# A change to a kernel

A Trainium2 kernel in raw Bass. Each change is traced through the code before it is run; then its result is given, and at the end why.

## The inputs

From the reference program:

~~~python
D_MODEL = 1024
BATCH = 1
SEQ = 256
DEPTH = 2
DEC_BATCH = 8
DEC_SEQ = 1
PAST_LEN = 1024
PAGE_SIZE = 128
HEAD_DIM = 64
MOBA_HEADS = 8
NSA_HEADS = 8
NSA_KV_HEADS = 2
NSA_GROUP = NSA_HEADS // NSA_KV_HEADS
ATTN_HEADS = MOBA_HEADS + NSA_HEADS
MOBA_BLOCK = 256
MOBA_TOPK = 3
CMP_BLOCK = 32
CMP_HIDDEN = 2 * HEAD_DIM
SEL_BLOCK = 64
SEL_TOPK = 16
WINDOW = 512
WIN_QBLOCK = 128
Q_CHUNK = 16
NUM_BUCKETS = 32
MAX_DISTANCE = 128
S5_GROUP_CH = 16
S5_GROUPS = D_MODEL // S5_GROUP_CH
S5_STATE = 64
DT_MIN = 0.001
DT_MAX = 0.1
D_FF = 4 * D_MODEL
N_ATTN_LAYERS = (DEPTH + 1) // 2
N_SSM_LAYERS = DEPTH // 2
MOBA_W = MOBA_HEADS * HEAD_DIM
NSA_Q_W = NSA_HEADS * HEAD_DIM
NSA_KV_W = NSA_KV_HEADS * HEAD_DIM
IN_COLS = 3 * MOBA_W + NSA_Q_W + 6 * NSA_KV_W + 3 * NSA_HEADS
SCALE = HEAD_DIM ** -0.5
EPS = 1e-6
kernel_name = "moba_nsa_s5_hybrid_step"
~~~

The reference program's inputs, by name, type and shape:

~~~text
x_prompt: float32 [1, 256, 1024]
x_sample: float32 [8, 1, 1024]
cache_moba_kv: float32 [1, 80, 128, 2, 8, 64]
cache_nsa_kv: float32 [1, 80, 128, 4, 2, 64]
state_nsa_win: float32 [1, 8, 512, 2, 2, 64]
state_s5: float32 [1, 8, 2, 64, 64]
page_table: int32 [8, 8]
c_prompt: float32 [1, 1024]
c_sample: float32 [8, 1024]
rel_bias: float32 [32, 16]
attn_norm_g: float32 [1, 1024]
attn_ada_w: float32 [1, 1024, 3072]
attn_ada_b: float32 [1, 3072]
attn_w_in: float32 [1, 1024, 2840]
attn_qk_g: float32 [1, 6, 64]
nsa_cmp_pos: float32 [1, 2, 32, 64]
nsa_cmp_w1: float32 [1, 2, 2048, 128]
nsa_cmp_w2: float32 [1, 2, 128, 64]
attn_w_out: float32 [1, 1024, 1024]
ssm_norm_g: float32 [1, 1024]
ssm_ada_w: float32 [1, 1024, 3072]
ssm_ada_b: float32 [1, 3072]
s5_a_re: float32 [1, 64, 64]
s5_a_im: float32 [1, 64, 64]
s5_log_dt: float32 [1, 64]
s5_b_re: float32 [1, 64, 64, 16]
s5_b_im: float32 [1, 64, 64, 16]
s5_c_re: float32 [1, 64, 16, 64]
s5_c_im: float32 [1, 64, 16, 64]
s5_d: float32 [1, 1024]
s5_w_glu: float32 [1, 1024, 2048]
mlp_norm_g: float32 [2, 1024]
mlp_ada_w: float32 [2, 1024, 3072]
mlp_ada_b: float32 [2, 3072]
mlp_w1: float32 [2, 1024, 4096]
mlp_w2: float32 [2, 4096, 1024]
~~~

## The kernel

This version passes the check below. Parts that the changes do not touch are left out, as marked.

~~~python
from contextlib import ExitStack
import concourse.bass as bass
from concourse import mybir
F32 = mybir.dt.float32
I32 = mybir.dt.int32
ALU = mybir.AluOpType
ACT = mybir.ActivationFunctionType
AX = mybir.AxisListType.X
DS = bass.DynSlice
P = 128
D = 1024
KC = D // P
TP, TS = 256, 8
T = TP + TS
PAST, PAGE = 1024, 128
PAGES = PAST // PAGE
# ... lines 17 to 20 left out
MQ, MK, MV, NQ, KCMP, VCMP, KSEL, VSEL, KWIN, VWIN, GATE = 0, 512, 1024, 1536, 2048, 2176, 2304, 2432, 2560, 2688, 2816
SCALE = HD ** -0.5
EPS = 1e-6
NEG = -1e30
CMP = 32
SEG = 128
NT = 32
# ... lines 28 to 35 stand in the diff
ROUND = 12582912.0
def at(ap, *dims):
    return bass.AP(tensor=ap.tensor, offset=ap.offset, ap=[list(ap.ap[0])] + [list(d) for d in dims])
SLOTS = 4
SEQ = dict(ada0=0, cmp=6, w_in=8, ada1=14, ada2=20, cmp_p=26, ada3=28, w_out=34)
MLP_START = 36
# ... lines 42 to 48 left out
KVS = 8
KV_CMP, KV_MK, KV_MV, KV_SK, KV_WK, KV_SV, KV_WV, KV_END = 0, 32, 96, 160, 176, 184, 200, 208
# ... lines 51 to 55 left out
class Signals:
    def __init__(self, sem):
        self.small_loaded = sem("small_loaded")
        self.x_loaded = sem("x_loaded")
        self.s5_rows_loaded = sem("s5_rows_loaded")
        self.s5_loaded = sem("s5_loaded")
        self.ones_made = sem("ones_made")
# ... lines 63 to 65 left out
        self.small_tr = sem("small_tr")
        self.small_ev = sem("small_ev")
        self.bias_mm = sem("bias_mm")
# ... lines 69 to 72 left out
        self.x_tr = sem("x_tr")
        self.x_ev = sem("x_ev")
        self.sq_ready = sem("sq_ready")
# ... lines 76 to 98 left out
        self.pb_mm = sem("pb_mm")
        self.pb_ev = sem("pb_ev")
# ... lines 101 to 168 left out
        self.ada_row = sem("ada_row")
        self.ada_tr = sem("ada_tr")
        self.c_loaded = sem("c_loaded")
# ... lines 172 to 183 left out
def program(nc, I, O):
    scratch = nc.dram_tensor("toeplitz_rows", [16, 384], F32).ap()
    with ExitStack() as ctx:
# ... lines 187 to 190 left out
        xT = sb("xT", [P, KC, T])
        hT = sb("hT", [P, KC, T])
        sq = sb("sq", [P, KC, T])
        ring = sb("ring", [P, SLOTS, 4096])
        ones = sb("ones", [P, P])
        cst = sb("cst", [P, C_ALL])
        mods = sb("mods", [P, 4, 24, 9])
        vT = sb("vT", [P, 136])
        cT = sb("cT", [P, KC, 32])
        ident = cst[:, C_ID:C_ID + 128]
# ... lines 201 to 204 left out
        def take(n, rows=P):
            a = arena[0:rows, used[0]:used[0] + n]
            used[0] += n
            return a
        z = take(2 * IN_COLS).rearrange("p (t c) -> p t c", t=2)
        zs = take(IN_COLS, TS)
        kv = take(KVS * 512).rearrange("p (s c) -> p s c", s=KVS)
        pbuf = take(2304)
        qb = take(8 * 512).rearrange("p (b c) -> p b c", b=8)
        bias = take(8 * 256).rearrange("p (h k) -> p h k", h=8)
        kvc = take(512)
        qkT = take(2048)
        qkg = take(384).rearrange("p (i d) -> p i d", i=6)
        spt = take(1536)
        biasP, biasC, biasO, biasCP = take(128), take(8), take(16, 8), take(128)
        s_win, own = take(256), take(192, 8)
        m1, mx, diag, lsum, lrec = take(64), take(1, 64), take(64, 64), take(64), take(1)
        gcol, gtmp = take(3, 64), take(24, 64)
        ss, sss, gates, gates_s = take(56), take(28, 8), take(48), take(24, 8)
        posT, pbias, w2c = take(32), take(2), take(128)
        kvp, kpd, kcTp, s_cs, s_cp = take(256, 8), take(256, 8), take(16), take(64), take(128)
        nmin, lrow, wrow = take(8), take(8), take(8)
        ssc, cw, m16, l16, s4 = take(8), take(16), take(16), take(16), take(256, 8)
        pcT = take(512, 8)
        dm, gt = take(8), take(8)
        assert used[0] <= ARENA, used[0]
        onehot = arena[0:33, 0:OH_ALL]
        xrow = [qb[:, 0:2, :].rearrange("p b c -> p (b c)"), qb[:, 2:4, :].rearrange("p b c -> p (b c)"),
                qb[0:TS, 4:6, :].rearrange("p b c -> p (b c)")]
        rel = qb[0:33, 6, 0:16]
# ... lines 235 to 241 stand in the diff
        zs_part = qkT[:, 0:1024].rearrange("p (i c) -> p i c", i=2)
        hs32 = pbuf[:, 2048:2304].rearrange("p (k b) -> p k b", k=KC)
        pairs = arena[:, 0:8192]
        p_pairs = kvc
        sp_, pT = spt[:, 0:768], spt[:, 768:1536]
# ... lines 247 to 251 left out
        actT = take(32 * T).rearrange("p (f t) -> p f t", f=32)
        BT = take(LAG * 2048).rearrange("p (e r k n) -> p e r k n", e=4, r=2, k=8)
        cosT = take(NT * STEPS).rearrange("p (e k t) -> p e k t", e=4, k=8)
        sinT = take(NT * STEPS).rearrange("p (e k t) -> p e k t", e=4, k=8)
        decT = take(NT * STEPS).rearrange("p (e k t) -> p e k t", e=4, k=8)
        h0 = take(512).rearrange("p (b r q) -> p b r q", b=8, r=2)
        xs5 = take(512).rearrange("p (b r q) -> p b r q", b=8, r=2)
        st = take(24 * 32).rearrange("p (i q) -> p i q", i=24)
        work = take(4096)
# ... lines 261 to 263 left out
        CT = upper.rearrange("p (m r k c) -> p m r k c", m=LAG, r=2, k=8)
# ... lines 265 to 277 left out
        U = [sqf[:, c:c + 1024].rearrange("p (k e t) -> p k e t", k=4, e=4) for c in (1024, 0)]
        yT = sq
# ... lines 280 to 283 left out
        sig = arena[:, 2112:2112 + 2 * T].rearrange("p (i t) -> p i t", i=2)
        glu = arena[:, 2640:2640 + 2 * T].rearrange("p (i t) -> p i t", i=2)
        psum = ctx.enter_context(nc.psum_tensor("psum", [P, 8, 512], F32))
        bank = [psum[:, i, :] for i in range(8)]
        N = Signals(sem)
# ... lines 289 to 293 left out
        def pages_at(first, n):
            _, values = nc.values_load_multi_w_load_instructions(pt[0:1, DS(first, n)], [mybir.EngineType.SP], min_val=0, max_val=POOL - 1)
            return [DS(v, 1) for v in values]
        @block.sync
        def _(sp):
# ... lines 299 to 306 stand in the diff
                (vecA[72:96, :], I["mlp_ada_b"][1].rearrange("(r c) -> r c", c=P)),
                (vecA[96:104, :], I["attn_norm_g"].rearrange("a (r c) -> (a r) c", c=P)),
                (vecA[104:112, :], I["ssm_norm_g"].rearrange("a (r c) -> (a r) c", c=P)),
                (vecA[112:120, :], I["s5_d"].rearrange("a (r c) -> (a r) c", c=P)),
                (vecB, I["mlp_norm_g"].rearrange("a (r c) -> (a r) c", c=P)),
                (posrow, I["nsa_cmp_pos"][0].rearrange("a (i e) d -> (a i) (e d)", e=2)),
                (w2c.rearrange("p (a d) -> p a d", a=2), I["nsa_cmp_w2"][0].rearrange("a h d -> h a d")),
                (qkg, I["attn_qk_g"][0].partition_broadcast(P)),
            ]
# ... lines 316 to 325 stand in the diff
                with sp.Fori(0, TS) as r:
                    found = runs(r)
                    for j in range(KVS):
                        sp.wait_ge(kv_free[j], r + first // KVS + 1)
                        sp.dma_start(kv[:, j, :], moba[found[j], :, col:col + 512].rearrange("n p c -> (n p) c")
                                     ).then_inc(kv_full[j], 16)
            def nsa_units(first, col):
                with sp.Fori(0, 2) as r:
                    for u in range(KVS):
                        if u % 2 == 0:
                            found = pages_at(r * 32 + u * 4, 8)
                        sp.wait_ge(kv_free[u], r + first // KVS + 1)
                        for g in range(4):
                            sp.dma_start(kv[:, u, g * P:(g + 1) * P],
                                         nsa[found[4 * (u % 2) + g], :, col:col + P].rearrange("n p c -> (n p) c")
                                         ).then_inc(kv_full[u], 16)
            def window_units(first, which):
                for b in range(TS):
                    sp.wait_ge(kv_free[b], first // KVS + 1)
                    sp.dma_start(kv[:, b, :].rearrange("p (t c) -> p t c", t=4),
                                 I["state_nsa_win"][0, b, :, which].rearrange("(t p) k d -> p t (k d)", p=P)
                                 ).then_inc(kv_full[b], 16)
            def cmp_units(r):
                for u in range(KVS):
                    if u % 4 == 0:
                        found = pages_at(r * 16 + u * 2, 8)
                    sp.wait_ge(kv_free[u], r + 1)
# ... lines 353 to 357 left out
            sp.wait_ge(N.bias_ev, 1)
            sp.dma_start(scratch, tz).then_inc(N.tz_stored, 16)
            sp.wait_ge(N.tz_stored, 16)
            toeplitz = [bass.AP(tensor=scratch.tensor, offset=h0_ * 384, ap=[[1, P], [384, 8], [1, 256]])
                        for h0_ in (0, 8)]
            sp.dma_start(bias, toeplitz[0]).then_inc(N.bias_back, 16)
# ... lines 364 to 370 left out
            sp.wait_ge(N.pr_log, 4)
            sp.dma_start(bias, toeplitz[1]).then_inc(N.bias_back, 16)
# ... lines 373 to 376 left out
            sp.wait_ge(N.x_ready, 1)
            sp.wait_ge(N.z_stored, 16 * 6)
# ... lines 379 to 391 left out
            for n, (dst, src) in enumerate(loads):
                sp.dma_start(dst, src).then_inc(N.s5_rows_loaded if n < 4 else N.s5_loaded, 16)
            sp.dma_start(O["win_sample"][0, :, 0:511].rearrange("b t a k d -> b (t a k d)"),
                         I["state_nsa_win"][0, :, 1:512].rearrange("b t a k d -> b (t a k d)")).then_inc(N.y_stored, 16)
            sp.wait_ge(N.fin_ev, 2)
            sp.dma_start(O["s5_prompt"][0, 0].rearrange("r (q j) n -> (r q) (j n)", j=2), finrow[0:64, 0, :]).then_inc(N.y_stored, 16)
            sp.dma_start(O["s5_sample"][0].rearrange("(a b) r (q j) n -> (b r q) a (j n)", b=2, j=2), finrow[:, 1:5, :]).then_inc(N.y_stored, 16)
            for t in range(3):
                sp.wait_ge(N.y_out_ev, 2 * (t + 1))
                dst = O["y_prompt"][0, t * P:(t + 1) * P, :] if t < 2 else O["y_sample"].rearrange("b t d -> (b t) d")
                sp.dma_start(dst, yrow[0:P if t < 2 else TS, t, :]).then_inc(N.y_stored, 16)
            sp.wait_ge(N.y_stored, 16 * 6)
        @block.gpsimd
        def _(pool):
            nc.gpsimd.memset(ones[:], 1.0).then_inc(N.ones_made, 1)
            nc.gpsimd.memset(cT[:], 0.0).then_inc(N.ones_made, 1)
# ... lines 408 to 438 left out
            def load_mlp(layer):
                base = PANEL["w1_%d" % layer]
                w1 = by_rows(I["mlp_w1"][layer])
                with pool.Fori(0, 4) as it:
                    for j in range(SLOTS):
                        pool.wait_ge(N.mm_done, it * 8 + mlp_done(base + j - SLOTS + 1))
                        pool.dma_start(panels[:, j, :].rearrange("p (k c) -> p k c", k=KC),
                                       w1[:, :, DS(it * 1024 + j * 256, 256)]).then_inc(mlp_full_at[j], 16)
# ... lines 447 to 454 left out
            for i in range(8):
                n = PANEL["glu"] + i
                pool.wait_ge(N.mm_done, mlp_done(n - SLOTS + 1))
                for half in range(2):
                    pool.dma_start(panels[:, n % SLOTS, :].rearrange("p (k z c) -> p k z c", k=KC, z=2)[:, :, half, :],
                                   by_rows(I["s5_w_glu"][0])[:, :, half * D + P * i:half * D + P * i + P]
# ... lines 461 to 469 left out
        def ada_row(i):
            return hT[:, 4 + 2 * (i % 2):6 + 2 * (i % 2), 0:TP]
        GROUPS = ((0, 16, 0), (NQ, 8, 16), (KSEL, 2, 24), (KWIN, 2, 26))
        S_GROUPS = ((MK, 8, 8),) + GROUPS[1:]
        GAINS = ((MQ, 8, 0), (MK, 8, 1), (NQ, 8, 2), (KSEL, 2, 4), (KWIN, 2, 5))
        ADA_SEQ = (SEQ["ada0"], SEQ["ada1"], SEQ["ada2"], SEQ["ada3"])
        GAIN_AT = (96, 120, 104, 128)
        @block.tensor
        def _(pe):
# ... lines 479 to 508 stand in the diff
                    pe.wait_ge(ring_full[seq % SLOTS], panel_full(seq))
                    if i >= 2:
                        pe.wait_ge(N.ada_row, 6 * n + i - 1)
                    for k in range(KC):
                        last = mm(mm_banks[i % 2][group(k), 0:512], cT[:, k, :], ring[:, seq % SLOTS, 512 * k:512 * k + 512],
                                  start=(k < 4), stop=(k >= 4))
                    last.then_inc(N.mm_done, 4)
                    if i:
                        turn_back(i - 1)
                    between(i)
                if end == 6:
                    turn_back(5)
            def squares_part(n, k):
                cols = TP if n else T
                pe.wait_ge(N.sq_ready, 8 * n + k + 1)
                last = mm(bank[6][:, 0:cols], ones[:], (hT if n == 3 else sq)[:, k, 0:cols], start=(k == 0), stop=(k == KC - 1),
                          skip_group_check=True)
                if k == KC - 1:
                    if n:
                        pe.wait_ge(N.x_ready, n)
                        for g in range(4):
                            rows = slice(32 * g, 32 * g + 32)
                            last = mm(bank[6][rows, TP:T], ones[:, rows], ss8, start=False, stop=True, skip_group_check=True)
                    last.then_inc(N.ssq_ready, 1)
# ... lines 533 to 535 left out
            def turn_unit(seq):
                pe.wait_ge(kv_full[seq % KVS], kv_full_value(seq))
                if seq >= 2:
                    pe.wait_ge(N.cmp_ev, seq - 1)
                    pe.wait_ge(N.cmp_odd, seq - 1)
                for x in range(4):
                    last = tr(bank[2 + seq % 2][:, P * x:P * x + P],
                              kv[:, seq % KVS, 256 * (x % 2) + P * (x // 2):256 * (x % 2) + P * (x // 2) + P])
                    if x == 0 and seq % (2 * KVS):
# ... lines 545 to 569 stand in the diff
                seq = SEQ["cmp"] + kind
# ... lines 571 to 578 stand in the diff
                    for seq in range(2 * KVS, 4 * KVS):
                        turn_unit(seq)
                pe.wait_ge(N.cmp_ev, 2 * KVS * (half + 1))
# ... lines 582 to 587 stand in the diff
                                  start=(i == 0), stop=(i == CMP // 2 - 1))
                        if kind == 0 and i == 0:
                            last.then_inc(kv_free[KVS - 1], 1)
                if half:
                    last.then_inc(N.mm_done, 8)
                else:
                    last.then_inc(N.cmp_mm, 1)
            def spread_q(col, banks):
                for b in range(TS):
                    if b >= 2:
                        pe.wait_ge(N.q_bc_ev, b - 1)
                    mm(banks[b % 2][:, 0:512], ident[0:TS, b:b + 1].to_broadcast([TS, P]), zs[:, col:col + 512],
# ... lines 600 to 602 left out
            pe.wait_ge(N.small_ev, 1)
            pe.wait_ge(N.padded_ready, 1)
            for p in range(6):
# ... lines 606 to 614 left out
                for t in range(2):
# ... lines 616 to 621 left out
                    if t == 0:
# ... lines 623 to 626 left out
                        mm(total[0:TS, 0:w], cst[:, C_SL:C_SL + TS], zs_part[:, p % 2, 0:w], start=True, stop=True).then_inc(N.zs_sum, 1)
# ... lines 628 to 643 left out
            mm(bank[5][0:64, 0:24], cst[0:8, C_GT:C_GT + 64], gates_s, start=True, stop=True).then_inc(N.small_tr, 1)
# ... lines 645 to 654 left out
            pe.wait_ge(N.ada_row, 6 * 2 + SLOTS)
# ... lines 656 to 669 left out
            def softmax_sums(br, last_dim, mine):
# ... lines 671 to 679 left out
                if br == 0:
                    for half in range(2):
                        for par in range(2):
                            rows, cols = slice(64 * half + 32 * par, 64 * half + 32 * par + 32), slice(32 * half, 32 * half + 32)
                            mm(l[rows, :], lsum[:, cols], ones[:, 0:1], start=True, stop=False)
                            last = mm(l[rows, :], mine[:, cols], ones[0:8, 0:1], start=False, stop=True)
# ... lines 686 to 691 left out
            def p_of(half, b4, pg):
                return pbuf[:, 1024 * half + 256 * b4 + 32 * pg:1024 * half + 256 * b4 + 32 * pg + 32]
            def moba_pv(r):
                for j in range(KVS):
                    seq, half, pg = KV_MV + KVS * r + j, j % 2, 4 * (r % 2) + j // 2
                    rows = slice(64 * half + 32 * (pg % 2), 64 * half + 32 * (pg % 2) + 32)
                    pe.wait_ge(kv_full[seq % KVS], kv_full_value(seq))
                    mm(bank[5][rows, 0:512], p_of(half, r // 2, pg), kv[:, seq % KVS, :],
                       start=(r == 0 and pg < 2), stop=(r == 7 and pg == 7)).then_inc(kv_free[seq % KVS], 1)
            pe.wait_ge(N.small_ev, 2)
            moba_pv(0)
            ada(2, bank[2:4], bank[6], first=SLOTS)
            for kind in range(2):
                seq = SEQ["cmp_p"] + kind
# ... lines 706 to 714 stand in the diff
                for half in range(2):
                    for h in range(KVH):
                        c = ((kind * 2 + half) * 2 + h) * 64
                        last = mm(bank[7][:, c:c + 64], hg[:, (kind * 2 + h) * 256 + P * half:(kind * 2 + h) * 256 + P * half + P],
                                  w2c[:, 64 * kind:64 * kind + 64], start=True, stop=True)
            for kind in range(2):
                for h in range(KVH):
                    c = 64 + (kind * 2 + h) * 64
                    last = mm(bank[4][0:8, c:c + 64], hg[:, 1024 + (kind * 2 + h) * 8:1032 + (kind * 2 + h) * 8],
                              w2c[:, 64 * kind:64 * kind + 64], start=True, stop=True)
            last.then_inc(N.cmp2_mm, 1)
            pe.wait_ge(N.kdup_ready, 1)
            for h in range(KVH):
                last = tr(bank[4][:, 384 + 8 * h:392 + 8 * h], kpd[:, P * h:P * h + P], 8)
            last.then_inc(N.kcp_tr, 1)
            def pair_scores(i):
                if i:
                    pe.wait_ge(N.pr_log, i)
                for pr in range(2):
                    if i < 4:
                        r = slice(64 * pr, 64 * pr + 64)
                        q = qkT[r, TP * i:TP * i + TP]
                        k = qkT[r, 1024 + TP * i:1024 + TP * i + TP]
# ... lines 738 to 745 left out
            def pair_rest(i):
# ... lines 747 to 758 left out
                if i >= 4:
# ... lines 760 to 765 left out
                    rows = slice(64 * (h % 2), 64 * (h % 2) + 64)
# ... lines 767 to 770 left out
                for pr in range(2):
                    if i < 4:
                        rows, v = slice(64 * pr, 64 * pr + 64), MV + 64 * (2 * i + pr)
# ... lines 774 to 812 left out
            def score_keys(n):
                pe.wait_ge(N.keys_ev, n + 1)
                for x in range(4):
                    i = 4 * n + x
                    b, out = (i // 8, bank[6][:, 8 * i:8 * i + 8]) if n < 16 else (n - 16, bank[1][:, 8 * i - 256:8 * i - 248])
                    for g in range(4):
                        rows = slice(32 * g, 32 * g + 32)
# ... lines 820 to 851 left out
            def pages_pv(br, mine, vcol, units, tiles):
                softmax_sums(br, m1, mine)
                for u in range(units[1] - units[0]):
                    seq = units[0] + u
                    pe.wait_ge(kv_full[seq % KVS], kv_full_value(seq))
                    for g in range(4):
                        b, pg = divmod(4 * u + g, tiles)
# ... lines 859 to 881 left out
            for i in range(2):
                seq = SEQ["w_out"] + i
                pe.wait_ge(ring_full[seq % SLOTS], panel_full(seq))
                for ch in range(4):
                    if i:
                        pe.wait_ge(N.out_free, ch + 1)
# ... lines 888 to 957 left out
            def c_turn():
                pe.wait_ge(N.s5_rows_ev, 1)
                pe.wait_ge(N.s5_loaded, 16 * (S5_LOADS - 4))
# ... lines 961 to 998 left out
            def states_in(half):
# ... lines 1000 to 1002 left out
                for kk in range(4):
                    for e in range(4):
                        for r in range(2):
                            c = TP * r + STEPS * kk
                            for g in range(4):
                                rows = slice(32 * g, 32 * g + 32)
# ... lines 1009 to 1013 left out
            def y_of(k):
                out = y_bank(k)
                for d in range(LAG - 1):
                    for e in range(4):
                        rows = slice(32 * e, 32 * e + 32)
# ... lines 1019 to 1032 left out
            for k in range(KC):
                for r in range(2):
                    for e in range(4):
                        c = 64 * k + 32 * r + 8 * e
                        for g in range(4):
                            rows = slice(32 * g, 32 * g + 32)
# ... lines 1039 to 1056 left out
            tr(bank[0][0:64, 0:P], xlast).then_inc(N.fin_tr, 1)
# ... lines 1058 to 1065 left out
            for n in range(8):
# ... lines 1067 to 1070 left out
                for zi in range(2):
                    b = 2 * (n % 3) + zi
                    for k in range(KC):
                        last = mm(bank[b][:, 0:T], panels[:, seq % SLOTS, 256 * k + P * zi:256 * k + P * zi + P],
                                  yT[:, k, :], start=(k == 0), stop=(k == KC - 1))
                    last.then_inc(N.mm_done, 1)
                if n:
                    squares_part(3, n - 1)
            squares_part(3, KC - 1)
# ... lines 1080 to 1082 left out
            for t in range(3):
                rows = P if t < 2 else TS
                for half in range(2):
                    for k in range(4):
                        last = tr(bank[2 * t + half][0:rows, P * k:P * k + P], xT[:, 4 * half + k, P * t:P * t + rows])
                    last.then_inc(N.y_tr, 1)
        @block.scalar
        def _(act):
            step = [0]
            def then(ins):
                step[0] += 1
# ... lines 1094 to 1104 stand in the diff
            def root(n):
                act.wait_ge(N.r_ready, 2 * n + 1)
                f(sq[:, 0, :], sq[:, 0, :], ACT.Sqrt).then_inc(N.rt_ready, 1)
            def shift(n, halfway=lambda: None):
                for k in range(KC):
                    act.wait_ge(N.h_mul, 8 * n + k + 1)
# ... lines 1111 to 1113 left out
            def norm(n, halfway=lambda: None):
                for k in range(KC - 1):
                    square(n, k)
                f(warm[:], ones[:, 0:1], ACT.Sqrt)
                square(n, KC - 1)
                root(n)
                shift(n, halfway)
            def ada_evac(n, banks, between=lambda i: None, first=0, end=6):
                for i in range(first, end):
                    act.wait_ge(N.mm_done, 4 * (ADA_SEQ[n] + i + 1))
                    if 6 * n + i >= 2:
                        act.wait_ge(N.ada_tr, 6 * n + i - 1)
                    nc.scalar.copy(ada_row(i), banks[i % 2][:, 0:512].rearrange("p (k c) -> p k c", k=2)).then_inc(N.ada_row, 1)
                    between(i)
            def cmp_evac(n):
                act.wait_ge(N.cmp_tr, n + 1)
                for e in range(2):
                    last = nc.scalar.copy(pairs_of(n, e, 0), turned_of(n, e, 0))
                last.then_inc(N.cmp_ev, 1)
# ... lines 1133 to 1147 stand in the diff
                        cmp_evac(n)
                if half:
# ... lines 1150 to 1156 stand in the diff
                last.then_inc(N.gelu_ev, 1)
            def spread_evac(banks):
                for b in range(TS):
                    act.wait_ge(N.q_bc, b + 1)
                    nc.scalar.copy(qb[:, b, :], banks[b % 2][:, 0:512]).then_inc(N.q_bc_ev, 1)
            act.wait_ge(N.tz_stored, 16)
            for p in range(6):
                w = min(512, IN_COLS - 512 * p)
                act.wait_ge(N.zs_mm, p + 1)
                nc.scalar.copy(zs_part[:, p % 2, 0:w], bank[3 * (p % 2) + 2][:, 0:w]).then_inc(N.zs_rows, 1)
                for t in range(2):
                    act.wait_ge(N.mm_done, 4 * (SEQ["w_in"] + p) + (4 if t else 1))
                    nc.scalar.copy(z[:, t, 512 * p:512 * p + w], bank[3 * (p % 2) + t][:, 0:w]).then_inc(N.z_ev, 1)
                    if t == 0:
                        act.wait_ge(N.zs_sum, p + 1)
                        nc.scalar.copy(zs[:, 512 * p:512 * p + w], bank[6 + p % 2][0:TS, 0:w]).then_inc(N.z_ev, 1)
# ... lines 1173 to 1175 left out
                elif p == 1:
# ... lines 1177 to 1189 left out
            for kh in range(KVH):
                rows = slice(64 * kh, 64 * kh + 64)
                last = nc.scalar.copy(at(qT[rows, :, GRP * kh:], (1, GRP), (8, 8)), bank[0][rows, 32 * kh:32 * kh + 32].rearrange(
                    "p (h b) -> p h b", b=8))
            last.then_inc(N.q_bc_ev, 1)
            def turn_evac(n0):
                for g in range(4):
                    act.wait_ge(N.qk_tr, n0 + g + 1)
                    nc.scalar.copy(qkT[:, 512 * g:512 * g + 512], bank[2 + g % 2][:, 0:512]).then_inc(N.qk_ev, 1)
# ... lines 1199 to 1208 left out
            nc.scalar.copy(p_pairs, bank[2][:, 0:512]).then_inc(N.cmp_ev, 1)
            def exp_pages(br, src, tiles, mine):
                act.wait_ge(N.log_ready, br + 1)
                for half in range(2):
                    f(at(pbuf[:, 1024 * half:], (264, 4), (32, tiles), (1, 8)),
                      at(src[:, 32 * tiles * half:], (8 * tiles, 4), (8, tiles), (1, 8)), ACT.Exp)
                f(mine, mine, ACT.Exp).then_inc(N.p_exp, 1)
# ... lines 1216 to 1223 stand in the diff
            f(ssc[:, 0:4], ssc[:, 0:4], ACT.Sqrt)
            f(ssc[0:8, 4:6], ssc[0:8, 4:6], ACT.Sqrt).then_inc(N.kc_std, 1)
            def pair_exp(i):
                act.wait_ge(N.pr_log, i + 1)
                buf = sps[i % 2]
# ... lines 1229 to 1234 left out
            def pair_evac(i):
# ... lines 1236 to 1238 left out
                nc.scalar.copy(pTs[i % 2].rearrange("p (a c) -> p a c", a=2), psum[:, 2:4, 0:384]).then_inc(N.pr_tev, 1)
                if i >= 4:
                    act.wait_ge(N.cp_tr, i - 3)
                    c = TP * (i % 2)
                    nc.scalar.copy(pcT[:, c:c + TP], bank[4][0:8, TP:2 * TP]).then_inc(N.cp_tev, 1)
            def pair_out(i):
                chunk = i if i < 4 else 4 + (i - 4) // 2
                if i < 4 or i % 2:
                    act.wait_ge(N.pr_pv, i + 1)
                    nc.scalar.copy(hT[:, chunk, 0:TP], bank[6 + chunk % 2][:, 0:TP]).then_inc(N.pr_oev, 1)
# ... lines 1249 to 1258 left out
            for n in range(24):
# ... lines 1260 to 1262 left out
                nc.scalar.copy(keysT[:, n % 2, :], bank[2 + n % 2][:, 0:512]).then_inc(N.keys_ev, 1)
# ... lines 1264 to 1272 left out
            def relu_first(seg, between=lambda e: None):
                for m in range(8):
# ... lines 1275 to 1277 left out
                    f(actT[:, 8 * seg + m, :], bank[m % 4][:, 0:T], ACT.Relu).then_inc(N.relu_ev, 1)
# ... lines 1279 to 1289 left out
            def relu_last():
                act.wait_ge(N.x_ready, 3)
                act.sem_inc(N.relu_ev, 4)
                with act.Fori(0, 2) as it:
                    for m in range(16):
                        act.wait_ge(N.mm_done, it * 16 + mlp_done(PANEL["w1_1"]) + m + 1)
                        f(actT[:, DS(it * 16 + m, 1), :], psum[:, m % 4:m % 4 + 1, 0:T], ACT.Relu).then_inc(N.relu_ev, 1)
# ... lines 1297 to 1314 left out
            nc.scalar.copy(K3.rearrange("p k d c -> p k (d c)"), at(bank[4], (P, 8), (1, 96))).then_inc(N.s5_b_ev, 1)
# ... lines 1316 to 1330 left out
            nc.scalar.copy(finrow[:, 1:5, :].rearrange("p a c -> p (a c)"), bank[6][:, 0:512]).then_inc(N.fin_ev, 1)
            act.wait_ge(N.y_ev, 1)
            f(yT[:, :, TP:T], yT[:, :, TP:T], ACT.Gelu_apprx_tanh).then_inc(N.gelu_ready, 1)
            for k in range(KC):
                if k == 4:
                    act.wait_ge(N.fin_tr, 2)
                    nc.scalar.copy(finrow[0:64, 0, :], bank[0][0:64, 0:P]).then_inc(N.fin_ev, 1)
                act.wait_ge(N.y_ev, k + 2)
                f(yT[:, k, 0:TP], yT[:, k, 0:TP], ACT.Gelu_apprx_tanh).then_inc(N.gelu_ready, 1)
            for n in range(8):
# ... lines 1341 to 1345 left out
                f(sig[:, n % 2, :], bank[2 * (n % 3) + 1][:, 0:T], ACT.Sigmoid).then_inc(N.sig_ready, 1)
# ... lines 1347 to 1351 left out
            for t in range(3):
                rows = P if t < 2 else TS
# ... lines 1354 to 1358 left out
        def _(dve):
# ... lines 1360 to 1365 left out
            stt, red, cp = nc.vector.scalar_tensor_tensor, nc.vector.tensor_reduce, nc.vector.tensor_copy
# ... lines 1367 to 1376 left out
            def norm_root(n):
                dve.wait_ge(N.ssq_ready, n + 1)
                r = sq[:, 0, :]
                ts(r, bank[6][:, 0:T], 1.0 / D, EPS, ALU.mult, ALU.add).then_inc(N.r_ready, 1)
# ... lines 1381 to 1385 left out
            def norm_out(n):
                r, hs = sq[:, 0, :], hT[:, :, TP:T]
                tt(hs, hs, at(r[:, TP:T], (0, 8), (1, 8)), ALU.mult).then_inc(N.dve_step, 1)
                step[0] += 1
                for k in range(KC):
# ... lines 1391 to 1394 left out
                    else:
                        stt(out=hT[:, k, 0:TP], in0=xT[:, k, 0:TP], scalar=mods[:, n, 8 + k, 0:1], in1=r[:, 0:TP],
# ... lines 1397 to 1403 left out
            def add_out(n, src, k, gate, t8):
                stt(out=xT[:, k, 0:TP], in0=src[:, 0:TP], scalar=gate[:, 0:1],
                    in1=xT[:, k, 0:TP], op0=ALU.mult, op1=ALU.add)
                tt(t8, src[:, TP:T], gate[:, 1:9], ALU.mult).then_inc(N.out_free, 1)
            def add_samples(n, count):
                dve.wait_ge(N.out_free, count)
                xs = xT[:, :, TP:T]
# ... lines 1411 to 1414 left out
                    then(tt(tmp8x, xs, xs, ALU.mult))
                    red(ss8, at(cT[:, 0, 0:], (1, 8), (32, 8)), AX, ALU.add).then_inc(N.x_ready, 1)
                    scale_samples(n + 1)
                dve.wait_ge(N.x_ready, n + 1)
            tmp8x = cT[:, :, 0:8]
# ... lines 1420 to 1431 stand in the diff
            cp(at(biasP, (64, 2), (8, 8), (1, 8)), at(bank[5][:, 0:128], (8, 2), (16, 8), (1, 8)))
            cp(biasC, bank[5][:, 128:136])
            cp(biasO, bank[5][0:8, 136:152])
            for par in range(2):
                last = cp(at(biasCP[:, 64 * par:], (32, 2), (8, 4), (1, 8)), at(bank[5][:, 152 + par:], (64, 2), (2, 4), (8, 8)))
            last.then_inc(N.bias_ev, 1)
            cp(s4.rearrange("p (b i) -> p b i", b=8), at(ident[0:8, 0:8], (1, 8), (0, 32)))
            for half in range(2):
                cp(dm[64 * half:64 * half + 64, :], cst[0:64, C_DM:C_DM + 8])
                for par in range(2):
                    rows = slice(64 * half + 32 * par, 64 * half + 32 * par + 32)
                    last = cp(gt[rows, :], cst[32 * half:32 * half + 32, C_G:C_G + 8])
            then(last)
            def cmp_evac(n):
                dve.wait_ge(N.cmp_tr, n + 1)
                for e in range(2):
                    last = cp(pairs_of(n, e, 1), turned_of(n, e, 1))
# ... lines 1449 to 1459 left out
            def head_norms(zv, ssv, groups, first, rows, tiles, n):
                for t in range(tiles):
                    off = 0
                    for c0, nh, _ in groups:
                        zc = zv(c0, nh * 64, t)
                        last = tt(pbuf[0:rows, off:off + nh * 64], zc, zc, ALU.mult)
# ... lines 1466 to 1477 left out
            cp(hs32[:, :, 0:TS], hT[:, :, TP:T]).then_inc(N.padded_ready, 1)
# ... lines 1479 to 1489 left out
            with dve.Fori(0, TS) as b:
                for pg in range(PAGES):
                    dve.wait_ge(kv_full[pg], b * 16 + kv_full_value(KV_MK + pg))
                    if pg % 2 == 0:
                        dve.wait_ge(N.scored, b * 4 + pg // 2 + 1)
                    tt(prod[:, 512 * (pg % 2):512 * (pg % 2) + 512], kv[:, pg, :], qb[:, DS(b, 1), :].rearrange("p b c -> p (b c)"),
                       ALU.mult).then_inc(kv_free[pg], 1)
                    if pg % 2:
                        dve.wait_ge(kv_free[pg], b + KV_MK // KVS + 2)
# ... lines 1499 to 1503 left out
            cp(m1[:, 0:1], s_raw[:, 0:1]).then_inc(N.moba_scored, 1)
# ... lines 1505 to 1538 left out
            dve.wait_ge(N.small_tr, 2)
            then(tt(gtmp.rearrange("p (h j) -> p h j", j=3), bank[5][0:64, 0:24].rearrange("p (h j) -> p h j", j=3),
                    at(cst[0:64, C_DM:], (1, 8), (0, 3)), ALU.mult))
            red(gcol, at(gtmp, (1, 3), (3, 8)), AX, ALU.add).then_inc(N.small_ev, 1)
# ... lines 1543 to 1559 left out
            def soft(br, src, tiles, mine):
# ... lines 1561 to 1564 left out
                ts(diag, ident[0:64, 0:64], mx[:, 0:1], None, ALU.mult).then_inc(N.mx_diag, 1)
# ... lines 1566 to 1600 left out
            cp(kpd.rearrange("p (h r d) -> p h r d", h=2, r=2), at(kvp, (64, 2), (0, 2), (1, 64))).then_inc(N.kdup_ready, 1)
            dve.wait_ge(N.kcp_tr, 1)
            cp(kcTp, bank[4][:, 384:400]).then_inc(N.kcp_ev, 1)
# ... lines 1604 to 1655 left out
            def turned(n):
                dve.wait_ge(N.osum_mm, n + 1)
                cp(hT[:, 4 * n:4 * n + 4, TP:T], bank[2][:, 0:32].rearrange("p (c b) -> p c b", c=4)).then_inc(N.oTs_ready, 1)
            weights(0)
            stt(out=omoba.rearrange("p (h d) -> p h d", d=64), in0=bank[5][:, 0:512].rearrange("p (h d) -> p h d", d=64),
                scalar=lrec[:, 0:1], in1=at(dm, (1, 8), (0, 64)), op0=ALU.mult, op1=ALU.mult).then_inc(N.osum_ready, 1)
# ... lines 1662 to 1730 left out
            cp(s5row[:, 2, :].rearrange("p (j n) -> p j n", j=2), at(s5dt, (1, 2), (0, 64))).then_inc(N.s5_rows_made, 1)
            dve.wait_ge(N.s5_rows_tr, 1)
            cp(st[:, 0:3, :].rearrange("p i q -> p (i q)"), bank[4][:, 0:96])
            cp(h0.rearrange("p b r q -> p (b r q)"), bank[5][:, 0:512]).then_inc(N.s5_rows_ev, 1)
# ... lines 1735 to 1761 left out
            dve.wait_ge(N.s5_loaded, 16 * (S5_LOADS - 4))
# ... lines 1763 to 1818 left out
            for r in range(2):
                for hb in range(2):
                    src = bank[4 + 2 * r + hb][:, 0:512].rearrange("p (a c) -> p a c", c=16)
                    mask = at(cst[:, C_MC:], (0, 4), (1, 8), (0, 16))
                    dst = CT[:, 0, r, 4 * hb:4 * hb + 4, :]
# ... lines 1824 to 1946 left out
            cp(xlast.rearrange("p (r q) -> p q r", r=2), X[:, :, :, STEPS]).then_inc(N.fin_ready, 1)
# ... lines 1948 to 1978 left out
def _constants():
# ... lines 1980 to 1987 left out
    onehot = np.concatenate([
# ... lines 1989 to 2020 left out
~~~

## The check

Each version is built for the chip and then run in the instruction-level simulator with its race detector on. The run must end, and the outputs must be finite and agree with the reference within bounds. A version can fail by a data race, a semaphore race, a deadlock, NaN or inf, wrong values, a read of memory that it has not written, or a refusal by the build. The simulator fills memory that was never written with NaN and refuses most reads of bytes that still belong to an earlier tile.

## Change 1, to the kernel above

~~~diff
--- before.py
+++ after.py
@@ -28,8 +28,8 @@
 LAG = 4
 STEPS = TP // LAG
 ARENA = 28672
-EARLY = (0, 2, 4, 7, 10, 13, 16)
-SMALL, S5_LOADS = 15, 12
+EARLY = (0, 0, 0, 4, 8, 12, 16)
+SMALL, S5_LOADS = 14, 12
 OH_TZ, OH_PG, OH_CS, OH_OWN, OH_CP, OH_ALL = 0, 384, 1408, 1536, 1544, 3592
 C_ID, C_MB, C_G, C_DM, C_AM, C_NI, C_MC, C_OM, C_GT, C_JM, C_SL, C_ALL = 0, 128, 130, 138, 146, 150, 154, 162, 226, 290, 294, 303
 TWO_PI_A, TWO_PI_B, TWO_PI_C = 6.28125, 0.0019350051879882812, 3.019916050561733e-07
@@ -235,7 +235,9 @@
         crow, csil = pbuf[0:9, 0:1024], pbuf[0:9, 1024:2048]
         vecA, vecB = pbuf[0:120, 2048:2176], pbuf[0:16, 2176:2304]
         posrow, tz = qkT[0:32, 0:128], qkT[0:16, 128:512]
+        pb_rows = qkT[:, 512:768]
         sqf = sq[:, :, :].rearrange("p k t -> p (k t)")
+        cp_rows = sqf[:, 512:768]
         prod, s_raw, s_log = sqf[:, 0:1024], sqf[:, 1024:1536], sqf[:, 1536:2048]
         hg = spt[:, 0:1056]
         keysT, qT = qb[:, 0:2, :], qb[:, 2, 0:64].rearrange("p (b h) -> p b h", b=8)
@@ -299,8 +301,12 @@
             sp.dma_start(pt[:], I["page_table"].rearrange("b (o p) -> o (b p)", o=1)).then_inc(N.c_loaded, 16)
             sp.dma_start(crow[0:1, :], I["c_prompt"]).then_inc(N.c_loaded, 16)
             sp.dma_start(crow[1:9, :], I["c_sample"]).then_inc(N.c_loaded, 16)
+            sp.dma_start(cst[:], I["c_cst"]).then_inc(N.c_loaded, 16)
+            for t in range(2):
+                sp.dma_start(xrow[t], I["x_prompt"][0, t * P:(t + 1) * P, :]).then_inc(N.x_loaded, 16)
+            sp.dma_start(xrow[2], I["x_sample"].rearrange("b t d -> (b t) d")).then_inc(N.x_loaded, 16)
             small = [
-                (cst[:], I["c_cst"]), (onehot, I["c_onehot"]), (rel[0:32, :], I["rel_bias"]), (rel[32:33, :], I["c_one"]),
+                (onehot, I["c_onehot"]), (rel[0:32, :], I["rel_bias"]), (rel[32:33, :], I["c_one"]),
                 (vecA[0:24, :], I["attn_ada_b"].rearrange("a (r c) -> (a r) c", c=P)),
                 (vecA[24:48, :], I["mlp_ada_b"][0].rearrange("(r c) -> r c", c=P)),
                 (vecA[48:72, :], I["ssm_ada_b"].rearrange("a (r c) -> (a r) c", c=P)),
@@ -316,10 +322,7 @@
             assert len(small) == SMALL
             for dst, src in small:
                 sp.dma_start(dst, src).then_inc(N.small_loaded, 16)
-            for t in range(2):
-                sp.dma_start(xrow[t], I["x_prompt"][0, t * P:(t + 1) * P, :]).then_inc(N.x_loaded, 16)
-            sp.dma_start(xrow[2], I["x_sample"].rearrange("b t d -> (b t) d")).then_inc(N.x_loaded, 16)
-            sp.wait_ge(N.c_loaded, 48)
+            sp.wait_ge(N.c_loaded, 64)
             moba = I["cache_moba_kv"][0].rearrange("n p a h d -> n p (a h d)")
             nsa = I["cache_nsa_kv"][0].rearrange("n p a h d -> n p (a h d)")
             def moba_units(first, col, runs):
@@ -479,30 +482,43 @@
             mm = nc.tensor.matmul
             def tr(out, in_, rows=P):
                 return nc.tensor.transpose(out, in_, ident[0:rows, 0:rows])
-            pe.wait_ge(N.small_loaded, 16 * SMALL)
-            tr(bank[1][:, 0:120], vecA, 120)
-            tr(bank[1][:, 120:136], vecB, 16)
-            tr(bank[1][:, 136:168], posrow, 32).then_inc(N.small_tr, 1)
             pe.wait_ge(N.csil_ready, 1)
             for k in range(KC):
                 last = tr(bank[0][:, 9 * k:9 * k + 9], csil[:, P * k:P * k + P], 9)
             last.then_inc(N.c_tr, 1)
-            pe.wait_ge(N.x_loaded, 48)
-            for k in range(KC):
-                if k >= 2:
-                    pe.wait_ge(N.x_ev, k - 1)
-                for t in range(3):
-                    rows = P if t < 2 else TS
-                    last = tr(bank[2 + k % 2][:, P * t:P * t + rows], xrow[t][:, P * k:P * k + P], rows)
-                last.then_inc(N.x_tr, 1)
+            def x_turn():
+                pe.wait_ge(N.x_loaded, 48)
+                for k in range(KC):
+                    if k >= 2:
+                        pe.wait_ge(N.x_ev, k - 1)
+                    for t in range(3):
+                        rows = P if t < 2 else TS
+                        last = tr(bank[2 + k % 2][:, P * t:P * t + rows], xrow[t][:, P * k:P * k + P], rows)
+                    last.then_inc(N.x_tr, 1)
+            def small_turn():
+                pe.wait_ge(N.small_loaded, 16 * SMALL)
+                tr(bank[6][:, 0:120], vecA, 120)
+                tr(bank[6][:, 120:136], vecB, 16)
+                tr(bank[6][:, 136:168], posrow, 32).then_inc(N.small_tr, 1)
+                mm(bank[4][0:16, 0:384], rel, onehot[:, OH_TZ:OH_TZ + 384], start=True, stop=True)
+                for pg in range(PAGES):
+                    mm(bank[5][:, 16 * pg:16 * pg + 16], onehot[:, OH_PG + P * pg:OH_PG + P * pg + P], rel, start=True, stop=True)
+                mm(bank[5][:, 128:136], onehot[:, OH_CS:OH_CS + P], rel[:, 8:16], start=True, stop=True)
+                mm(bank[5][0:8, 136:152], onehot[:, OH_OWN:OH_OWN + 8], rel, start=True, stop=True)
+                for tn in range(16):
+                    last = mm(bank[5][:, 152 + 8 * tn:160 + 8 * tn], onehot[:, OH_CP + P * tn:OH_CP + P * tn + P], rel[:, 8:16],
+                              start=True, stop=True)
+                last.then_inc(N.bias_mm, 1)
             def group(k):
                 return slice(32 * (k % 4), 32 * (k % 4) + 32)
             def ada(n, mm_banks, dst, between=lambda i: None, first=0, end=6):
                 def turn_back(i):
                     pe.wait_ge(N.ada_row, 6 * n + i + 1)
                     for ch in range(4):
-                        last = mm(dst[:, (4 * i + ch) * 9:(4 * i + ch) * 9 + 9], ada_row(i)[:, ch // 2, P * (ch % 2):P * (ch % 2) + P],
-                                  cst[:, C_SL:C_SL + 9], start=True, stop=True)
+                        for g in range(4):
+                            c = P * (ch % 2) + 32 * g
+                            last = mm(dst[32 * g:32 * g + 32, (4 * i + ch) * 9:(4 * i + ch) * 9 + 9], ada_row(i)[:, ch // 2, c:c + 32],
+                                      cst[:, C_SL:C_SL + 9], start=True, stop=True)
                     last.then_inc(N.ada_tr, 1)
                 for i in range(first, end):
                     seq = ADA_SEQ[n] + i
@@ -545,25 +561,23 @@
                         last.then_inc(kv_free[(seq - 1) % KVS], 1)
                 last.then_inc(N.cmp_tr, 1)
             def turn_early(i):
-                if i == 0:
+                if i == 2:
                     pe.wait_ge(N.x_ev, 8)
                 for seq in range(EARLY[i], EARLY[i + 1]):
                     turn_unit(seq)
-            pe.wait_ge(N.small_ev, 1)
-            mm(bank[4][0:16, 0:384], rel, onehot[:, OH_TZ:OH_TZ + 384], start=True, stop=True)
-            for pg in range(PAGES):
-                mm(bank[5][:, 16 * pg:16 * pg + 16], onehot[:, OH_PG + P * pg:OH_PG + P * pg + P], rel, start=True, stop=True)
-            mm(bank[5][:, 128:136], onehot[:, OH_CS:OH_CS + P], rel[:, 8:16], start=True, stop=True)
-            mm(bank[5][0:8, 136:152], onehot[:, OH_OWN:OH_OWN + 8], rel, start=True, stop=True)
-            for tn in range(16):
-                last = mm(bank[5][:, 152 + 8 * tn:160 + 8 * tn], onehot[:, OH_CP + P * tn:OH_CP + P * tn + P], rel[:, 8:16],
-                          start=True, stop=True)
-            last.then_inc(N.bias_mm, 1)
+            def beside(i):
+                if i == 0:
+                    x_turn()
+                elif i == 1:
+                    small_turn()
+                elif i == 2:
+                    pe.wait_ge(N.small_ev, 1)
+                    for k in range(KC):
+                        squares_part(0, k)
+                turn_early(i)
+            pe.wait_ge(N.ones_made, 1)
             pe.wait_ge(N.c_ev, 1)
-            pe.wait_ge(N.ones_made, 1)
-            for k in range(KC):
-                squares_part(0, k)
-            ada(0, bank[0:2], bank[7], turn_early)
+            ada(0, bank[0:2], bank[7], beside)
             pe.wait_ge(N.bias_ev, 1)
             w1k = []
             for kind in range(2):
@@ -571,8 +585,8 @@
                 pe.wait_ge(ring_full[seq % SLOTS], panel_full(seq))
                 w1k.append(ring[:, seq % SLOTS, 0:2048].rearrange("p (i h) -> p i h", i=CMP // 2))
                 for i in range(CMP // 2):
-                    last = mm(bank[4][:, kind:kind + 1], w1k[kind][:, i, :], posT[:, 16 * kind + i:16 * kind + i + 1],
-                              start=(i == 0), stop=(i == CMP // 2 - 1))
+                    last = mm(bank[4][group(i), P * kind:P * kind + P], posT[:, 16 * kind + i:16 * kind + i + 1].to_broadcast([P, 32]),
+                              w1k[kind][:, i, :], start=(i < 4), stop=(i >= 12))
             last.then_inc(N.pb_mm, 1)
             for half in range(2):
                 if half:
@@ -582,6 +596,11 @@
                 pe.wait_ge(N.cmp_odd, 2 * KVS * (half + 1))
                 if half:
                     pe.wait_ge(N.gelu_ev, 1)
+                else:
+                    pe.wait_ge(N.pb_ev, 1)
+                    for kind in range(2):
+                        last = mm(bank[5][:, kind:kind + 1], pb_rows[:, P * kind:P * kind + P], cst[:, C_SL:C_SL + 1], start=True, stop=True)
+                    last.then_inc(N.pb_mm, 1)
                 for kind in range(2):
                     for i in range(CMP // 2):
                         last = mm(bank[kind][:, 0:256], w1k[kind][:, i, :], at(pairs[:, 4096 * kind + P * i:], (2048, 2), (1, P)),
@@ -706,9 +725,16 @@
                 pe.wait_ge(ring_full[seq % SLOTS], panel_full(seq))
                 w1 = ring[:, seq % SLOTS, 0:2048].rearrange("p (i h) -> p i h", i=CMP // 2)
                 for i in range(CMP // 2):
-                    last = mm(bank[4][:, 16 * kind:16 * kind + 16], w1[:, i, :], at(p_pairs[:, 256 * kind + i:], (P, 2), (16, 8)),
-                              start=(i == 0), stop=(i == CMP // 2 - 1))
+                    last = mm(bank[4][group(i), P * kind:P * kind + P], at(p_pairs[:, i:], (16, 32)), w1[:, i, :],
+                              start=(i < 4), stop=(i >= 12))
                 last.then_inc(N.mm_done, 4)
+            pe.wait_ge(N.pb_ev, 3)
+            for kind in range(2):
+                for g in range(4):
+                    rows = slice(32 * g, 32 * g + 32)
+                    last = mm(bank[4][:, 256 + 16 * kind:272 + 16 * kind], cp_rows[rows, P * kind:P * kind + P],
+                              ident[rows, 32 * g + 16 * kind:32 * g + 16 * kind + 16], start=(g == 0), stop=(g == 3))
+            last.then_inc(N.pb_mm, 1)
             pe.wait_ge(N.mods_ready, 2)
             pe.wait_ge(N.gelu_ev, 3)
             for kind in range(2):
@@ -1094,11 +1120,8 @@
                 ins.then_inc(N.act_step, 1)
                 act.wait_ge(N.act_step, step[0])
             f = nc.scalar.activation
-            act.wait_ge(N.c_loaded, 48)
+            act.wait_ge(N.c_loaded, 64)
             f(csil, crow, ACT.Silu).then_inc(N.csil_ready, 1)
-            for k in range(KC):
-                act.wait_ge(N.x_tr, k + 1)
-                nc.scalar.copy(xT[:, k, :], bank[2 + k % 2][:, 0:T]).then_inc(N.x_ev, 1)
             def square(n, k):
                 act.wait_ge(N.out_free, 8 * (n - 1) + k + 1)
                 f((hT if n == 3 else sq)[:, k, 0:TP], xT[:, k, 0:TP], ACT.Square).then_inc(N.sq_ready, 1)
@@ -1133,15 +1156,23 @@
             def evac_early(i):
                 for n in range(EARLY[i], EARLY[i + 1]):
                     cmp_evac(n)
-            act.wait_ge(N.ones_made, 1)
-            act.wait_ge(N.x_ev, 8)
-            for k in range(KC):
-                f(sq[:, k, :], xT[:, k, :], ACT.Square).then_inc(N.sq_ready, 1)
-            root(0)
-            ada_evac(0, bank[0:2], evac_early)
+            def beside(i):
+                if i == 0:
+                    for k in range(KC):
+                        act.wait_ge(N.x_tr, k + 1)
+                        nc.scalar.copy(xT[:, k, :], bank[2 + k % 2][:, 0:T]).then_inc(N.x_ev, 1)
+                    act.wait_ge(N.x_ev, 8)
+                    for k in range(KC):
+                        f(sq[:, k, :], xT[:, k, :], ACT.Square).then_inc(N.sq_ready, 1)
+                if i == 2:
+                    root(0)
+                evac_early(i)
+            ada_evac(0, bank[0:2], beside)
             shift(0)
             act.wait_ge(N.pb_mm, 1)
-            nc.scalar.copy(pbias, bank[4][:, 0:2]).then_inc(N.pb_ev, 1)
+            nc.scalar.copy(pb_rows, bank[4][:, 0:256]).then_inc(N.pb_ev, 1)
+            act.wait_ge(N.pb_mm, 2)
+            nc.scalar.copy(pbias, bank[5][:, 0:2]).then_inc(N.pb_ev, 1)
             for half in range(2):
                 if half:
                     for n in range(2 * KVS, 4 * KVS):
@@ -1150,7 +1181,7 @@
                     act.wait_ge(N.mm_done, 4 * (SEQ["cmp"] + 2))
                 else:
                     act.wait_ge(N.cmp_mm, 1)
-                act.wait_ge(N.pb_ev, 1)
+                act.wait_ge(N.pb_ev, 2)
                 for kind in range(2):
                     last = f(at(hg[:, 512 * kind + P * half:], (256, 2), (1, P)), bank[kind][:, 0:256].rearrange("p (h c) -> p h c", h=2),
                              ACT.Gelu_apprx_tanh, bias=pbias[:, kind:kind + 1])
@@ -1216,8 +1247,10 @@
             exp_pages(0, s_log, 8, own[:, 0:64])
             ada_evac(2, bank[2:4], first=SLOTS)
             act.wait_ge(N.mm_done, 4 * (SEQ["cmp_p"] + 2))
+            nc.scalar.copy(cp_rows, bank[4][:, 0:256]).then_inc(N.pb_ev, 1)
+            act.wait_ge(N.pb_mm, 3)
             for kind in range(2):
-                last = f(hg[:, 1024 + 16 * kind:1040 + 16 * kind], bank[4][:, 16 * kind:16 * kind + 16], ACT.Gelu_apprx_tanh,
+                last = f(hg[:, 1024 + 16 * kind:1040 + 16 * kind], bank[4][:, 256 + 16 * kind:272 + 16 * kind], ACT.Gelu_apprx_tanh,
                          bias=pbias[:, kind:kind + 1])
             last.then_inc(N.gelu_ev, 1)
             act.wait_ge(N.kc_ss, 1)
@@ -1420,12 +1453,12 @@
             for u in range(KVS):
                 dve.sem_inc(kv_free[u], 1)
             dve.sem_inc(N.scored, 1)
-            dve.wait_ge(N.small_tr, 1)
-            cp(vT[:], bank[1][:, 0:136])
-            cp(posT, bank[1][:, 136:168]).then_inc(N.small_ev, 1)
             dve.wait_ge(N.c_tr, 1)
             dve.wait_ge(N.ones_made, 2)
             cp(cT[:, :, 0:9], bank[0][:, 0:72].rearrange("p (k j) -> p k j", k=KC)).then_inc(N.c_ev, 1)
+            dve.wait_ge(N.small_tr, 1)
+            cp(vT[:], bank[6][:, 0:136])
+            cp(posT, bank[6][:, 136:168]).then_inc(N.small_ev, 1)
             dve.wait_ge(N.small_ev, 1)
             dve.wait_ge(N.bias_mm, 1)
             cp(tz, bank[4][0:16, 0:384])
~~~

### Trace

1. Hunks, in order.
 - Constants: EARLY becomes (0,0,0,4,8,12,16); SMALL becomes 14.
 - Names: `pb_rows` is qkT[:,512:768]; `cp_rows` is sqf[:,512:768].
 - SP: cst moves to c_loaded (4 loads, wait 64); the x loads move ahead of the small loads.
 - PE: the x transposes, small transposes, bias matmuls and squares move inside ada(0). The small transposes use bank 6 instead of bank 1. turn_back splits into 32-column tiles.
 - PE pos bias: operands swapped, bank 4 columns 0:256, then bank 5 columns 0:2.
 - PE cmp_p: operands swapped, bank 4 columns 0:256, then an added reduction into bank 4 columns 256:288.
 - ACT: x copies, squares and root move into `beside`; copies of pb_rows and cp_rows are added; pb_ev targets change.
 - DVE: c_ev is now produced before small_ev.

2. Counts. The small list holds onehot, two rel pieces, seven vecA pieces, vecB, posrow, w2c and qkg, which is 14, matching SMALL. c_loaded gets pt, two crow pieces and cst: 4×16=64, the value both printed waits use. PE waits csil_ready, which ACT raises after c_loaded 64, so `ident` and C_SL are loaded before PE reads them. Any other c_loaded wait would be in lines left out.

3. Does moving work into ada(0) form a cycle?
 - i=0: PE runs its matmuls (mm_done 4), then x_turn. ACT copies ada_row (count 1), then takes x_tr 1..8, raises x_ev 8 and does the eight squares. PE's wait `x_ev, k - 1` is met in step.
 - i=1: mm_done 8, turn_back(0) on ada_row 1, then small_turn. DVE, past c_ev, takes small_tr and raises small_ev 1.
 - i=2: PE waits ada_row 1, runs its matmuls and turn_back(1), then small_ev 1, the squares (ssq_ready 1) and units 0..3. ACT copies row 2 after ada_tr 1, then root(0) waits r_ready from DVE, which needs ssq_ready. PE raises that before unit 2 waits cmp_ev 1.
 - i=5: units 12..15, so cmp_ev reaches 16, the half-0 wait.
 The DVE lines around norm_root are left out, but units 0 and 1 need no evacuation, so either DVE order proceeds. No cycle shows.

4. Do the moved pieces collide in memory? `pairs` is arena[:,0:8192] and overlaps onehot at 0:3592. The last onehot read is in small_turn (i=1). The first pair write follows cmp_tr 1, raised by a later PE instruction at i=2. The Trainium skill's tensor engine page says matmuls complete in program order, so that closes. Bank 6: DVE's reads end at small_ev 1, and PE waits for it before the squares. Bank 2/3: `if i == 2: pe.wait_ge(N.x_ev, 8)` precedes unit 0. Bank 0: c_ev precedes ada. rel is qb slot 6, x rows are slots 0..5. ACT's removed ones_made wait guarded nothing that the squares read; PE keeps its own.

5. turn_back: each of the four matmuls writes rows 32g..32g+32 with K=128 and M=32. These are column tiles, in disjoint quadrants, each with start and stop. The values equal the old 128-column product.

6. Pos bias. For i=0..15 the output is bank[4][group(i), 128·kind:+128]. Starts at i=0..3 open each quadrant once and stops at 12..15 end it, so kind 1 opens after kind 0 ended. All 128 rows × 256 columns are written, so the ACT copy to pb_rows reads no unwritten bytes. Each quadrant's 32 rows are equal because posT is broadcast; C_SL's first column is taken to pick one row per quadrant, the sum that turn_back already relies on. pb_mm goes 1 and 2, pb_ev goes 1 and 2; gelu waits pb_ev 2. bank 5 columns 0:2 are written after bias_ev. pb_rows lies beyond posrow and tz, and zs_part is written by ACT after pb_mm 2. Closed.

7. cmp_p values. `at(p_pairs[:, i:], (16, 32))` takes columns i+16m for m=0..31; the old kind offset 256 is m=16 and the old h step 128 is m+8, so both kinds sit in the 32 rows. The added matmul picks rows 16·kind..+16 of each 32-row group by ident and sums over g. The layout is right. ACT's cp_rows copy is ordered after prod's readers through scored and log_ready; pb_ev reaches 3, pb_mm reaches 3. Some sqf users are left out.

8. Which array tiles does the added reduction use? The lines are `cp_rows[rows, P * kind:P * kind + P]` as stationary with rows = 32g..32g+32, and `bank[4][:, 256 + 16 * kind:272 + 16 * kind]` as output.
 - kind 0, g=0: K=32 at partitions 0..31, row tile 0, output on all 128 partitions, columns 256:272.
 - g=1: row tile 32, the same output bytes; g=2 at 64; g=3 at 96 likewise.
 - kind 1: row tiles 0, 32, 64, 96 again, columns 272:288 of the same bank.
 Row tile, bank and quadrant decide whether these may overlap. The Trainium skill's PSUM page says different row tiles cannot access one PSUM bank at the same time, that software must keep them apart, and that two such TensorE writes into one bank and quadrant raise the collision at 4 or more columns. Here there are 16 columns and all four quadrants coincide.

9. Does anything separate them? Between g=0 and g=1 there is no wait and no semaphore; the only increment is `last.then_inc(N.pb_mm, 1)` after all eight. The tensor engine page says matmuls in distinct row groups run concurrently, starting about 4 ns apart. In-order completion does not forbid overlapping writes to the bank. The split in step 5 differs, since there the row span is 128 and the outputs are in different quadrants. The reductions of step 6 use K=128. So this is the one new place with distinct row tiles and a shared bank.

10. Remaining places. bank 4 columns 64.. for the second cmp layer are written after gelu_ev 3, which follows ACT's read of columns 256:288. kcp columns 384.. come later still. No other fault shows.

11. Weighing. The start order, counts, aliases and arithmetic close on the printed lines. The one fault found is the four row tiles accumulating into bank 4 with nothing between them, an unordered PSUM bank conflict. What is uncertain is whether the check treats two writes of one PE queue as ordered; then the version would pass. The forecast is a bank conflict at the cmp_p reduction.

Verdict before the run: it fails with a data race (chance of passing: 45 in 100).

### Result

The version failed with a data race.

~~~text
PsumBankConflict: PSUM bank conflict (core 0): PE WRITE(psum) and the earlier PE WRITE(psum) both use PSUM bank 4, partitions 0-31, and nothing orders them: the earlier instruction is PE instruction #980 and engine PE is only synchronized with PE instructions through #979. PSUM collision: two Tensor Engine matmuls from different row tiles (stationary operands at SBUF partitions 0 and 32, tiling mode 32x128) write the same PSUM bank quadrant (partitions 0-127 and 0-127) without ordering. The PE array runs different row tiles of one tiling mode concurrently; on trn2 this is NRT error 1004 (PSUM_COLLISION) at 4 or more fp32 columns per matmul and silently wrong sums at 1-2 columns.
Prior Instruction I-3969 :  PE Matmult wait:S[pb_ev]>=3 out=[dt.float32@psum_set+2304:[[4096, 128], [1, 16]]] in=[dt.float32@sb_cst_set:[[303, 32], [1, 16]], dt.float32@sb_sq_set+512:[[2112, 32], [1, 128]]] start_tensor_calc=True stop_tensor_calc=False tile_size=(32, 128) tile_position=(0, 0) 
Current Instruction I-3970 :  PE Matmult out=[dt.float32@psum_set+2304:[[4096, 128], [1, 16]]] in=[dt.float32@sb_cst_set+9728:[[303, 32], [1, 16]], dt.float32@sb_sq_set+68096:[[2112, 32], [1, 128]]] start_tensor_calc=False stop_tensor_calc=False tile_size=(32, 128) tile_position=(32, 0) 
~~~

## Trying a fix

Steps 8 and 9 found this: PE #980 (I-3969, `tile_position=(0, 0)`) and I-3970 (`(32, 0)`) are g=0 and g=1 of kind 0 in bank 4. The sum must use one row tile; full-height `ident` columns select the same rows, with zeros elsewhere.

~~~diff
--- before.py
+++ after.py
@@ -732,7 +732,6 @@
             for kind in range(2):
                 for g in range(4):
-                    rows = slice(32 * g, 32 * g + 32)
-                    last = mm(bank[4][:, 256 + 16 * kind:272 + 16 * kind], cp_rows[rows, P * kind:P * kind + P],
-                              ident[rows, 32 * g + 16 * kind:32 * g + 16 * kind + 16], start=(g == 0), stop=(g == 3))
+                    last = mm(bank[4][:, 256 + 16 * kind:272 + 16 * kind], cp_rows[:, P * kind:P * kind + P],
+                              ident[:, 32 * g + 16 * kind:32 * g + 16 * kind + 16], start=(g == 0), stop=(g == 3))
             last.then_inc(N.pb_mm, 1)
             pe.wait_ge(N.mods_ready, 2)
~~~

All eight matmuls now take 128 rows, so none lies in a different row tile and queue order suffices. Each adds rows 32g+16*kind onward, so the sum is unchanged; `cp_rows` is written on all 128 partitions, so the zeros meet no NaN. Counts stay as they were. The remaining risk is a fault hidden after instruction 980, likely in left-out lines that use `sqf`; a pass is expected. Chance of passing: 85 in 100.

The patched version passed the check.

The run confirms that the row tiles of this sum were the fault and that no second one was hidden behind it in the check; the patched version was not run on a chip. The patch cures it and keeps the rest of the change; only the overlap of the four row groups is given up. "must use one row tile" is too strong: separate banks, or waits between the matmuls, would also keep the writes apart. The other hunks were not tested alone.

## Why change 1 failed

The deciding rule is in the message and in the Trainium skill's PSUM page: different row tiles may not access one bank at once, and software must keep them apart. Queue order does not prevent this.

Before the change these lines had no such sum: every matmul of the cmp_p loop contracted all 128 partitions.

The fault is a chip's too. On trn2 the PSUM page measured error 1004 for such writes at four or more fp32 columns, and here there are 16 (this version was not run on a chip).

The trace in hindsight. Steps 8 and 9 decided it. One clause is false, step 3's "either DVE order proceeds": ACT runs root(0) before its first early evacuation and PE's unit 2 waits cmp_ev 1, so a DVE that took units 0 to 2 before norm_root would deadlock. The result settles the doubt of step 11: two PE writes of one queue, in one tiling mode and to one PSUM bank and quadrant, do not count as ordered across row tiles. Step 3 rested on left-out DVE lines around norm_root, step 7 on left-out users of sqf, and step 6 took the contents of C_SL as given. The patched version keeps all three pieces unchanged and passes, so none of them was a fault there.

To carry over. When a change adds matmuls that contract a partition slice narrower than the array, compare the operands' start partitions of every two matmuls that nothing but the queue orders. If they differ, both matmuls run in one tiling mode and the outputs share a PSUM bank and quadrant, PE queue order alone does not keep them apart.
